# A change to a kernel

A Trainium2 kernel in raw Bass. Each change is traced through the code before it is run; then its result is given, and at the end why.

## The inputs

From the reference program:

~~~python
D_MODEL = 1024
BATCH = 1
SEQ = 256
DEPTH = 1
HEAD_DIM = 64
N_HEADS_TOTAL = D_MODEL // HEAD_DIM
N_HEADS_MOBA = N_HEADS_TOTAL // 2
N_HEADS_SWA = N_HEADS_TOTAL - N_HEADS_MOBA
N_KV_SWA = 2
GQA_GROUP = N_HEADS_SWA // N_KV_SWA
MIX_WIDTH = N_HEADS_TOTAL * HEAD_DIM
MOBA_BLOCK = 256
MOBA_TOPK = 3
MOBA_QCHUNK = 16
SWA_WINDOW = 128
N_BUCKETS = 32
MAX_DISTANCE = 128
D_FF = 4 * D_MODEL
EPS = 1e-6
W_A = N_HEADS_MOBA * HEAD_DIM
W_QB = N_HEADS_SWA * HEAD_DIM
W_KVB = N_KV_SWA * HEAD_DIM
D_IN = 3 * W_A + W_QB + 2 * W_KVB
MIX_WIDTH_2 = 256
CONV_K = 3
GMLP_GROUPS = 4
GMLP_CHUNK = 128
SB_HEADS = MIX_WIDTH_2 // HEAD_DIM
FOX_HEADS = MIX_WIDTH_2 // HEAD_DIM
Q_BLOCK = 128
N_BRANCH = 4
FFN_HIDDEN = -(-8 * D_MODEL // (3 * 256)) * 256
IN_SPLIT_SIZES = (MIX_WIDTH_2, MIX_WIDTH_2, MIX_WIDTH_2, 2 * MIX_WIDTH_2, MIX_WIDTH_2, MIX_WIDTH_2, MIX_WIDTH_2,
                  MIX_WIDTH_2, MIX_WIDTH_2, MIX_WIDTH_2, FOX_HEADS, N_BRANCH * D_MODEL)
def setup_inputs(seed=0):
    out = dict(first_inputs(seed))
    for name, value in second_inputs(seed + 1).items():
        if name != "x":
            out[name + "_2"] = value
    return out
def setup_inputs(seed=0):
    import zlib
    import numpy as np
    out = dict(_drawn_inputs(seed))
    spreads = {}
    factors = {'sinks': 6.327,
     'b1': 5.465,
     'b2': 8.0,
     'gmlp_ln_g_2': 6.344,
     'gmlp_ln_b_2': 26.21,
     'fox_q_norm_g_2': 8.0,
     'fox_k_norm_g_2': 8.0,
     'b_spatial_2': 3.483,
     'norm_ffn_g_2': 3.115}
    for name, (base, spread) in spreads.items():
        noise = np.random.default_rng([zlib.crc32(name.encode()), seed]).standard_normal(out[name].shape)
        drawn = base * np.exp(spread * noise) if base else spread * noise
        out[name] = __import__('jax').numpy.asarray(drawn.astype(out[name].dtype))
    for name, factor in factors.items():
        out[name] = (out[name] * factor).astype(out[name].dtype)
    return out
~~~

## The kernel

This version passes the check below. Parts that the changes do not touch are left out, as marked.

~~~python
import numpy as np
import concourse.bass as bass
from concourse import mybir
from contextlib import ExitStack
P = 128
ROWS = 256
RT = ROWS // P
D = 1024
KT = D // P
HD = 64
SCALE = HD ** -0.5
EPS = 1e-6
NEG = -1e30
BIG = 3e38
N_HEADS = 16
N_MOBA = 8
N_KV = 2
WINDOW = 128
N_BUCKETS = 32
MAX_DISTANCE = 128
W_A = N_MOBA * HD
W_KV = N_KV * HD
D_IN = 3 * W_A + (N_HEADS - N_MOBA) * HD + 2 * W_KV
D_FF = 4 * D
MIX = 256
FF2 = 2816
N_BRANCH = 4
UNIT = 1024
RING = 4
FIRST_RING = 6
AHEAD = 3
DIST = 384
WMASK_ROW = 64
COPIES = 16
AUG = 36
C_CB, C_CC, C_CX, C_UV = 0, MIX, 2 * MIX, 3 * MIX
C_SBQ, C_SBK, C_SBV = 5 * MIX, 6 * MIX, 7 * MIX
C_FXQ, C_FXK, C_FXV, C_F = 8 * MIX, 9 * MIX, 10 * MIX, 11 * MIX
C_GATE = C_F + 4
V_N0, V_N2, V_C, V_EARLY = 0, 8, 16, 24
V_B1, V_NMIX, V_NFFN, V_CONV, V_GQ, V_GK, V_BSP, V_ROWS = 24, 56, 64, 72, 78, 79, 80, 84
C_SH1, C_SC1, C_G1, C_SH2, C_SC2, C_G2 = range(6)
M_SH1, M_SC1, M_SH2, M_SC2 = 0, 8, 16, 24
U_PROJ1 = 0
U_OUT1 = U_PROJ1 + D_IN // P
U_UP1 = U_OUT1 + KT
U_DOWN1 = U_UP1 + D_FF // P
U_PROJ2 = U_DOWN1 + D_FF // P
U_GB = U_PROJ2 + 22
U_OUT2 = U_GB + N_BRANCH * (KT + 2)
U_UP2 = U_OUT2 + KT
U_DOWN2 = U_UP2 + 2 * FF2 // P
U_END = U_DOWN2 + FF2 // P
ADA_FIRST = 2 * KT
ADA_UNITS = 5 * KT
def ada_after(u):
    return {5: 1, 6: 1, 7: 1, 8: 1, 9: 1, 10: 1, 11: 1, 12: 1, 13: 1, 14: 1, 15: 1, 16: 1, 17: 2, 18: 2, 19: 2, 20: 3, 21: 3}.get(u, 0)
def ada_units_after(u):
    first = ADA_FIRST + sum(ada_after(v) for v in range(u))
    return list(range(first, first + ada_after(u)))
def first_stream():
    order = [("ada", i) for i in range(ADA_FIRST)]
    i = ADA_FIRST
    for u in range(U_UP1):
        order.append(("w", u))
        order += [("ada", i + j) for j in range(ada_after(u))]
        i += ada_after(u)
    assert i == ADA_UNITS
    return order
BIAS_AFTER = [5, 17]
STREAM = first_stream()
PLACE = {item: place for place, item in enumerate(STREAM)}
def raw_place(u):
    if u < U_UP1:
        place = PLACE[("w", u)]
        return place % FIRST_RING, place // FIRST_RING + 1
    return u % RING, (u - U_UP1) // RING + 1
PROJ_SLOTS = {0: [12, 13], 1: [14], 2: [15, 16], 3: [17]}
OUT_SLOT = 5
SPLIT_SLOTS = {0: [15, 16], 1: [17], 2: [18], 4: [19], 6: [20], 8: [21], 10: [22], 12: [23], 14: [24], 16: [25], 17: [26]}
# ... lines 81 to 84 left out
N_IN1, N_Y1, N_FF1, N_Y2, N_MIX, N_FF2 = range(6)
RSTD_ORDER = [(N_IN1, 0), (N_IN1, 1), (N_Y1, 0), (N_FF1, 0), (N_Y1, 1), (N_FF1, 1),
              (N_Y2, 0), (N_MIX, 0), (N_Y2, 1), (N_MIX, 1), (N_FF2, 0), (N_FF2, 1)]
SQUARE_ORDER = [(n, r) for n in (N_IN1, N_FF1, N_MIX, N_FF2) for r in range(RT)]
X_PROJ1, X_UP1, X_PROJ2, X_OUT2, X_UP2 = range(5)
X_COUNT = RT * KT
PE_STEPS = {
# ... lines 92 to 97 left out
ACT_STEPS = {
# ... lines 99 to 102 left out
DVE_STEPS = {
# ... lines 104 to 108 left out
def steps_at(table, i):
    return [item for item, unit in table.items() if unit == i]
def build_program(nc, a):
    f32, f32r = mybir.dt.float32, mybir.dt.float32r
    ACT = mybir.ActivationFunctionType
    ALU = mybir.AluOpType
    AX = mybir.AxisListType
# ... lines 116 to 130 left out
    bias_dram = nc.dram_tensor("bias_by_distance", [N_HEADS, COPIES, DIST], f32, kind="Internal").ap()
    ctx = ExitStack()
    with ctx:
        def sb(name, shape, dt=f32, scope=ctx):
            return scope.enter_context(nc.sbuf_tensor(name, shape, dt))
        def sem(name):
            return ctx.enter_context(nc.semaphore(name))
# ... lines 138 to 141 left out
        xT = sb("xT", [P, KT, 2 * ROWS], f32r)
        x_eps = sb("x_rows", [P, RT, D + 16])[:, :, 0:D + 1]
        x = x_eps[:, :, 0:D]
        xr = sb("rows_tmp", [P, RT, D])
# ... lines 146 to 151 left out
        vT = sb("vT", [P, V_ROWS])
# ... lines 153 to 156 left out
        G1 = sb("G1", [P, D])
# ... lines 158 to 182 left out
        rstd = sb("rstd", [P, 6, RT])
# ... lines 184 to 228 left out
        acc = [ctx.enter_context(nc.psum_tensor(f"acc{i}", [P, 512], f32)) for i in range(4)]
        aux = [ctx.enter_context(nc.psum_tensor(f"aux{i}", [P, 512], f32)) for i in range(4)]
        first_full = [sem(f"first_full{i}") for i in range(FIRST_RING)]
        raw_full = [sem(f"raw_full{i}") for i in range(RING)]
        rounded, split_ready, unit_done, rows_ready = sem("rounded"), sem("split_ready"), sem("unit_done"), sem("rows_ready")
# ... lines 234 to 238 left out
        vec2_loaded, gain_loaded = sem("vec2_loaded"), sem("gain_loaded")
# ... lines 240 to 246 left out
        ss_ready, rstd_ready, normed, resid = sem("ss_ready"), sem("rstd_ready"), sem("normed"), sem("resid")
        nt_ready, tmpT_done, xT_ready = sem("nt_ready"), sem("tmpT_done"), sem("xT_ready")
# ... lines 249 to 269 left out
        dve_step, pool_step = sem("dve_step"), sem("pool_step")
        out_ready, out_done = sem("out_ready"), sem("out_done")
        block = ctx.enter_context(nc.Block())
        def slot_of(u):
            return u % RING
        def raw_slot(r):
            return raw[:, r, :] if r < RING else raw_more[:, r - RING, :]
        def col_src(w, col):
            return w[:, :, col:col + P]
        def proj1_col(k):
            if k < 8:
                return k * P
            if 12 <= k < 16:
                return 3 * W_A + (k - 12) * P
            return 3 * W_A + 512 + (k - 16) * P
# ... lines 285 to 290 left out
        def _(sp):
            def full(k):
                return raw_full[k % RING]
            def slot8(k):
                return raw[:, k % RING, :].rearrange("p (t n) -> p t n", t=KT)
            def slot2(k):
                return raw[:, k % RING, :].rearrange("p (t n) -> p t n", t=2)
            def slot_free(place):
                if place >= FIRST_RING:
                    kind, i = STREAM[place - FIRST_RING]
                    sp.wait_ge(ada_used if kind == "ada" else split_ready, i + 1)
            def free(u):
                sp.wait_ge(split_ready, u - RING + 1)
            for place, (kind, k) in enumerate(STREAM):
# ... lines 305 to 330 left out
                if (kind, k) == ("w", U_OUT1):
                    sp.dma_start(G1[:, :], norm_gains[1].partition_broadcast(P)).then_inc(gain_loaded, 16)
                if (kind, k) == ("w", U_UP1 - 1):
                    for dst, src in [
# ... lines 335 to 341 left out
                        sp.dma_start(dst, src).then_inc(late_loaded, 16)
                    sp.wait_ge(g2_used, 1)
                    sp.dma_start(G2[0:1, :], a["b_ada"][:, D * C_G2:]).then_inc(g2_full, 16)
            sp.wait_ge(ada_used, ADA_UNITS)
            with sp.Fori(0, D_FF // P // RING) as i:
                for k in range(RING):
                    free(U_UP1 + RING * i + k)
                    sp.dma_start(slot8(U_UP1 + k), w1[:, :, bass.ds(RING * P * i + P * k, P)]).then_inc(full(U_UP1 + k), 16)
            sp.dma_start(xr[:, 1, :], norm_gains[3].partition_broadcast(P)).then_inc(gain2_loaded, 16)
            with sp.Fori(0, D_FF // P // RING) as i:
                for k in range(RING):
                    free(U_DOWN1 + RING * i + k)
                    sp.dma_start(raw[:, slot_of(U_DOWN1 + k), :], w2[bass.ds(RING * P * i + P * k, P), :])\
                        .then_inc(full(U_DOWN1 + k), 16)
            for k, (form, col, g) in enumerate(PROJ2):
                free(U_PROJ2 + k)
                if form == "narrow":
                    sp.dma_start(slot2(U_PROJ2 + k), w_in2[:, 2 * g:2 * g + 2, col:col + 512]).then_inc(full(U_PROJ2 + k), 16)
                else:
                    sp.dma_start(slot8(U_PROJ2 + k), col_src(w_in2, col)).then_inc(full(U_PROJ2 + k), 16)
            for n in range(N_BRANCH):
                u0 = U_GB + n * (KT + 2)
                for k in range(KT + 2):
                    free(u0 + k)
                    if k < KT:
                        src = w_in2_rows[P * k:P * (k + 1), C_GATE + D * n:C_GATE + D * (n + 1)]
                    else:
                        src = w_branch[n, P * (k - KT):P * (k - KT + 1), :]
                    sp.dma_start(raw[:, slot_of(u0 + k), :], src).then_inc(full(u0 + k), 16)
            for k in range(KT):
                free(U_OUT2 + k)
                sp.dma_start(raw[:, slot_of(U_OUT2 + k), :], w_out2[P * k:P * (k + 1), :]).then_inc(full(U_OUT2 + k), 16)
            with sp.Fori(0, FF2 // P // 2) as i:
                for k in range(RING):
                    free(U_UP2 + RING * i + k)
                    sp.dma_start(slot8(U_UP2 + k), w_up2[:, :, bass.ds(2 * P * i + FF2 * (k % 2) + P * (k // 2), P)])\
                        .then_inc(full(U_UP2 + k), 16)
            for k in range(FF2 // P):
                free(U_DOWN2 + k)
# ... lines 381 to 387 left out
        def _(pool):
            steps = [0]
            def link(ins):
                steps[0] += 1
                ins.then_inc(pool_step, 1)
                pool.wait_ge(pool_step, steps[0])
            def rsqrt(out, tmp, in_, scale, n, done):
                link(nc.gpsimd.tensor_scalar(tmp, in_, scale, EPS, ALU.mult, ALU.add))
                nc.gpsimd.tensor_tensor(out, tmp, mhalf[:, 0:n], ALU.pow).then_inc(done, 1)
# ... lines 397 to 423 left out
            def norm_rstd(n, r):
                mean = ss[:, n, r, 0:1]
                if n in (N_Y1, N_Y2):
                    mean = ms[:, n, r:r + 1]
                    squared = 4 * (N_Y1, N_Y2).index(n) + 2 * r
                    pool.wait_ge(bank_squared, squared + 1)
                    link(nc.gpsimd.tensor_scalar(mean, ss[:, n, r, 0:1], 1.0, EPS, ALU.mult, ALU.add))
                    pool.wait_ge(bank_squared, squared + 2)
                    link(nc.gpsimd.tensor_tensor(mean, mean, ss[:, n, r, 1:2], ALU.add))
                else:
                    pool.wait_ge(ss_ready, SQUARE_ORDER.index((n, r)) + 1)
                nc.gpsimd.tensor_tensor(rstd[:, n, r:r + 1], mean, mhalf[:, 0:1], ALU.pow).then_inc(rstd_ready, 1)
# ... lines 436 to 477 left out
        def _(act):
            A = nc.scalar.activation
            def round_unit(full, raw_unit, wait_full, wait_free, s):
                act.wait_ge(full, wait_full)
                if wait_free is not None:
                    act.wait_ge(unit_done, wait_free)
                A(wh[:, s, :], raw_unit, ACT.Copy).then_inc(rounded, 1)
            def round_static(u):
                if u < U_END:
                    r, count = raw_place(u)
                    full = (first_full if u < U_UP1 else raw_full)[r]
                    round_unit(full, raw_slot(r), 16 * count, u - RING + 1 if u >= RING else None, slot_of(u))
            def round_looped(u0, i, k):
                s, count = raw_place(u0 + k)
                round_unit(raw_full[s], raw_slot(s), 16 * count + 16 * i, u0 + k - RING + 1 + RING * i, s)
            junk = [t[:, 0:D + 1] for t in (act_all, val_all)]
            def square_rows(n, r):
                A(junk[r if n == N_IN1 else 1], x_eps[:, r, :], ACT.Square, scale=D ** -0.5, accum_out=ss[:, n, r, 0:1]).then_inc(ss_ready, 1)
            def square_banks(n, r, rows, u_last):
                for c in range(2):
                    g = 2 * r + c
                    if g < 3:
                        act.wait_ge(rows_ready, 3 * rows + g + 1)
                    else:
                        act.wait_ge(unit_done, u_last + 1)
                    A(junk[0][:, 512 * c:512 * (c + 1)], acc[g][:, :], ACT.Square, scale=D ** -0.5, accum_out=ss[:, n, r, c:c + 1])\
                        .then_inc(bank_squared, 1)
            def from_transposed(t, r, kts, scale, bias=None):
                for kt in kts:
                    if kt % 4 == 0:
                        act.wait_ge(nt_ready, 4 * t + 2 * r + kt // 4 + 1)
                    if kt >= 4:
                        act.wait_ge(xT_ready, X_COUNT * t + (4 if r == 0 else KT + 2 * ((kt - 4) // 2 + 1)))
                    elif t > 0:
                        act.wait_ge(xT_ready, X_COUNT * t)
                    src = aux[2 * r + kt // 4][:, P * (kt % 4):P * (kt % 4 + 1)]
                    kw = {} if bias is None else {"bias": bias[:, kt:kt + 1]}
                    A(tmpT[:, kt % 4, P * r:P * (r + 1)], src, ACT.Identity, scale=scale[:, kt:kt + 1], **kw).then_inc(tmpT_done, 1)
            def from_transposed_plain(t, r):
                for half in range(2):
                    act.wait_ge(nt_ready, 4 * t + 2 * r + half + 1)
                    act.wait_ge(xT_ready, X_COUNT * t + (KT * r + 4 if half else 0))
                    A(tmpT[:, :, P * r:P * (r + 1)], aux[2 * r + half][:, :].rearrange("p (t n) -> p t n", t=4), ACT.Copy)\
                        .then_inc(tmpT_done, 4)
            def from_transposed_both(t, scale, bias, units):
                for kt in range(KT):
                    if kt % 2 == 0:
                        act.wait_ge(nt_ready, 4 * t + kt // 2 + 1)
                    if kt >= 4:
                        act.wait_ge(xT_ready, X_COUNT * t + 4 * ((kt - 4) // 2 + 1))
                    A(tmpT[:, kt % 4, :], aux[kt // 2][:, ROWS * (kt % 2):ROWS * (kt % 2) + ROWS], ACT.Identity,
                      scale=scale[:, kt:kt + 1], bias=bias[:, kt:kt + 1]).then_inc(tmpT_done, 2)
                    if kt in units:
                        round_static(units[kt])
# ... lines 532 to 535 left out
            act.wait_ge(vec_ready, 1)
            A(cT[:, :], vT[:, V_C:V_C + KT], ACT.Silu).then_inc(c_ready, 1)
            act.wait_ge(ada_zeroed2, 3)
            act.dma_start(ada_sum[0:1, 2 * D:], a["b_ada"][:, 2 * D:5 * D]).then_inc(ada_bias2, 16)
            act.wait_ge(relw_made, 2)
            for dst, src in [
                (relw[0:N_BUCKETS, :], a["rel_bias"]),
                (onehot[:, :], a["bucket_onehot"]),
                (sinks[:, :], a["sinks"][0].partition_broadcast(P)),
            ]:
                act.dma_start(dst, src).then_inc(misc_loaded, 16)
            late = [(V_B1, 32, a["b1"][0].rearrange("(t p) -> t p", p=P)),
                    (V_NMIX, KT, a["norm_mix_g_2"][0].rearrange("(t p) -> t p", p=P)),
                    (V_NFFN, KT, a["norm_ffn_g_2"][0].rearrange("(t p) -> t p", p=P)),
                    (V_CONV, 6, a["w_conv_2"][0].rearrange("j (t p) -> (j t) p", p=P)),
                    (V_BSP, 4, a["b_spatial_2"][0])]
            for row, n, src in late:
                act.dma_start(vrows2[row - V_EARLY:row - V_EARLY + n, :], src).then_inc(vec2_loaded, 16)
            for row, src in ((V_GQ, a["fox_q_norm_g_2"]), (V_GK, a["fox_k_norm_g_2"])):
                for half in range(2):
                    act.dma_start(vrows2[row - V_EARLY:row - V_EARLY + 1, HD * half:HD * (half + 1)], src).then_inc(vec2_loaded, 16)
            for r in range(RT):
                act.wait_ge(x_loaded, 16 * RT)
                square_rows(N_IN1, r)
            act.wait_ge(dist_done, 1)
            A(dist_rows[:, :], aux[1][0:N_HEADS, 0:DIST], ACT.Copy).then_inc(dist_copied, 1)
            act.wait_ge(dist_copied, 1)
            act.dma_start(bias_dram, dist_rows[:, :].unsqueeze(1).to_broadcast([N_HEADS, COPIES, DIST])).then_inc(dist_stored, 16)
            for r in range(RT):
                act.wait_ge(rstd_ready, r + 1)
                A(xr[:, r, :], x[:, r, :], ACT.Copy, scale=rstd[:, N_IN1, r:r + 1]).then_inc(normed, 1)
            act.wait_ge(vec_cols, 2)
            A(vT[:, V_EARLY:], aux[2][:, 0:V_ROWS - V_EARLY], ACT.Copy).then_inc(vec_ready, 1)
            for kt in range(KT):
                act.wait_ge(mod_psum, kt // 4 + 1)
# ... lines 571 to 595 left out
            def exp_head(h):
                for r in range(RT):
                    act.wait_ge(scored, 2 * h + r + 1)
                    lo, n = (0, 128) if r == 0 else (129, 256)
                    if N_MOBA <= h < N_HEADS:
                        n += 1
                    if r == 0 and h >= 2:
                        act.wait_ge(pt_psum, h - 1 if h < N_HEADS else h)
                    b = h % 2 if h < N_HEADS else 1
                    A(probs[:, b, lo:lo + n], logits[:, b, lo:lo + n], ACT.Exp, bias=nmax[:, h, r:r + 1], scale=-1.0,
                      accum_out=lsum[:, h, r:r + 1]).then_inc(exped, 1)
            def scale_head(h):
                b = h % 2
                act.wait_ge(sums_inverted, h + 1)
                A(probs[:, b, 0:128], probs[:, b, 0:128], ACT.Copy, scale=rsum[:, h, 0:1])
                A(probs[:, b, 129:385], probs[:, b, 129:385], ACT.Copy, scale=rsum[:, h, 1:2]).then_inc(p_scaled, 1)
            def copy_probsT(h):
                b = h % 2 if h < N_HEADS else 1
                act.wait_ge(pt_psum, h + 1)
                if h >= 2:
                    act.wait_ge(pv_done, h - 1 if h < N_HEADS else h)
                src = aux[2] if h < N_HEADS else aux[1]
                A(probsT[:, b, :], src[:, 0:384], ACT.Copy).then_inc(pt_copied, 1)
# ... lines 619 to 634 left out
            def gain_rows(g):
                for half in range(2):
                    act.wait_ge(g_psum, 2 * g + half + 1)
                    A((G1, G2)[g][:, 512 * half:512 * (half + 1)], aux[half][:, :], ACT.Copy).then_inc(g_ready, 1)
# ... lines 639 to 651 left out
            with act.Fori(0, D_FF // P // RING) as i:
                for k in range(RING):
# ... lines 654 to 659 left out
                    if k == 1:
                        act.wait_ge(g2_used, i + 1)
                        act.dma_start(xr[:, 0, :], w_ada_rows[bass.ds(P * i, P), D * C_G2:]).then_inc(g2_full, 16)
            with act.Fori(0, D_FF // P // RING - 1) as i:
                for k in range(RING):
# ... lines 665 to 667 left out
            act.wait_ge(ws_psum, 1)
            A(wspT[:, :, :], aux[2][:, :].rearrange("p (g t) -> p g t", g=4), ACT.Copy).then_inc(ws_copied, 1)
            act.wait_ge(late_loaded, 16 * 6)
            A(wfh[:, :, :], wf[:, :, :], ACT.Copy).then_inc(wf_split, 1)
            square_banks(N_Y2, 0, ROWS_DOWN1, U_PROJ2 - 1)
            round_static(U_PROJ2)
            act.wait_ge(resid, 3)
            square_rows(N_MIX, 0)
            round_static(U_PROJ2 + 1)
            square_banks(N_Y2, 1, ROWS_DOWN1, U_PROJ2 - 1)
            round_static(U_PROJ2 + 2)
            nmix = vT[:, V_NMIX:V_NMIX + KT]
            from_transposed(X_PROJ2, 0, range(KT), nmix)
            act.wait_ge(resid, 4)
            square_rows(N_MIX, 1)
            round_static(U_PROJ2 + 3)
            from_transposed(X_PROJ2, 1, range(KT), nmix)
            for k in range(22):
                if k >= 1:
                    round_static(U_PROJ2 + k + AHEAD)
                act.wait_ge(unit_done, U_PROJ2 + k + 1)
                if k == 3:
                    for r in range(RT):
                        A(gu[:, r, :], acc[r][:, :], ACT.Gelu_apprx_tanh).then_inc(acc_free, 1)
                elif 4 <= k < 6:
                    A(sbT[:, k - 4, :], acc[k - 2][:, 0:ROWS], ACT.Copy, scale=SCALE).then_inc(acc_free, 1)
                elif 6 <= k < 8:
                    A(sbT[:, k - 4, :], acc[k - 6][:, 0:ROWS], ACT.Copy).then_inc(acc_free, 1)
                elif k == 11:
                    for r in range(RT):
                        A(svq[:, r, :], acc[2 + r][:, :], ACT.Copy).then_inc(acc_free, 1)
                elif k == 15:
                    for r in range(RT):
                        A(fkv[:, r, :], acc[r][:, :], ACT.Copy).then_inc(acc_free, 1)
                elif 16 <= k < 20:
                    A(cbc[:, k - 16, :], acc[(2, 3, 0, 1)[k - 16]][:, 0:ROWS], ACT.Copy).then_inc(acc_free, 1)
            def softplus_parts(h):
                act.wait_ge(z_psum, h + 1)
                buf = logits[:, 0, 0:384]
                if h >= 1:
                    act.wait_ge(w_exped, h)
                A(buf, aux[0][:, 0:384], ACT.Abs).then_inc(z_abs, 1)
                act.wait_ge(z_abs, h + 1)
                A(buf, buf, ACT.Exp, scale=-1.0).then_inc(z_exp, 1)
                act.wait_ge(z_exp, h + 1)
                A(buf, buf, ACT.Ln, bias=1.0).then_inc(z_ln, 1)
# ... lines 714 to 769 left out
            from_transposed_plain(X_OUT2, 0)
            round_static(U_OUT2 + AHEAD)
            from_transposed_plain(X_OUT2, 1)
            for k in range(RING, KT):
                round_static(U_OUT2 + k)
            act.wait_ge(resid, 5)
            square_rows(N_FF2, 0)
            for k in range(AHEAD):
                round_static(U_UP2 + k)
            nffn = vT[:, V_NFFN:V_NFFN + KT]
            from_transposed(X_UP2, 0, range(4), nffn)
            act.wait_ge(resid, 6)
            square_rows(N_FF2, 1)
            from_transposed(X_UP2, 0, range(4, KT), nffn)
            from_transposed(X_UP2, 1, range(KT), nffn)
            with act.Fori(0, FF2 // P // 2) as i:
                for k in range(RING):
                    round_looped(U_UP2 + AHEAD, i, k)
                    act.wait_ge(unit_done, U_UP2 + k + 1 + RING * i)
                    act.wait_ge(hid_ready, RING + D_FF // P + 2 * i + k // 2 - 1)
                    A(act_t[:, k, :], acc[k][:, ROWS:], ACT.Copy).then_inc(part_copied, 1)
                    if k % 2 == 1:
                        act.wait_ge(acc_free, F_PROJ2 + RING * i + k)
                        A(act_t[:, k - 1, :], val_t[:, k - 1, :], ACT.Silu).then_inc(silu_done, 1)
# ... lines 794 to 796 left out
        def _(dve):
            V = nc.vector
            steps = [0]
            def link(ins):
                steps[0] += 1
                ins.then_inc(dve_step, 1)
                dve.wait_ge(dve_step, steps[0])
            def low_unit(wait, r, s):
                dve.wait_ge(rounded, wait)
                V.tensor_tensor(wl[:, s, :], raw_slot(r), wh[:, s, :].bitcast(f32), ALU.subtract).then_inc(split_ready, 1)
            def low_static(u):
                if u < U_END:
                    low_unit(u + 1, raw_place(u)[0], slot_of(u))
            def split(dst, src, done):
                link(V.tensor_copy(dst[:, 0:ROWS], src))
                V.tensor_tensor(dst[:, ROWS:], src, dst[:, 0:ROWS].bitcast(f32), ALU.subtract).then_inc(done, 1)
            def normalise(n, r):
                dve.wait_ge(rstd_ready, RSTD_ORDER.index((n, r)) + 1)
                V.tensor_scalar(xr[:, r, :], x[:, r, :], rstd[:, n, r:r + 1], None, ALU.mult).then_inc(normed, 1)
            def split_columns(t, r, kts, n):
                for kt in kts[::n]:
                    dve.wait_ge(tmpT_done, X_COUNT * t + KT * r + kt + n)
                    src = tmpT[:, kt % 4:kt % 4 + n, P * r:P * (r + 1)]
                    hi, lo = (xT[:, kt:kt + n, o + P * r:o + P * (r + 1)] for o in (0, ROWS))
                    link(V.tensor_copy(hi, src))
                    V.tensor_tensor(lo, src, hi.bitcast(f32), ALU.subtract).then_inc(xT_ready, n)
            def split_both(t, units):
                for kt in range(0, KT, 2):
                    dve.wait_ge(tmpT_done, X_COUNT * t + 2 * kt + 4)
                    src, dst = tmpT[:, kt % 4:kt % 4 + 2, :], xT[:, kt:kt + 2, :]
                    link(V.tensor_copy(dst[:, :, 0:ROWS], src))
                    V.tensor_tensor(dst[:, :, ROWS:], src, dst[:, :, 0:ROWS].bitcast(f32), ALU.subtract).then_inc(xT_ready, 4)
                    if kt + 1 in units:
                        low_static(units[kt + 1])
            def gated(n, r, c, gain):
                dve.wait_ge(bank_squared, 4 * (N_Y1, N_Y2).index(n) + 2 * r + c + 1)
                cols = slice(512 * c, 512 * (c + 1))
                ins = V.tensor_tensor(xr[:, r, cols], acc[2 * r + c][:, :], gain[:, cols], ALU.mult)
                if c == 1:
                    link(ins)
            def gated_residual(n, r):
                dve.wait_ge(rstd_ready, RSTD_ORDER.index((n, r)) + 1)
                V.scalar_tensor_tensor(out=x[:, r, :], in0=xr[:, r, :], scalar=rstd[:, n, r:r + 1], in1=x[:, r, :],
                                       op0=ALU.mult, op1=ALU.add).then_inc(resid, 1)
            def plain_residual(r, rows, u_last, half_done=None):
                for c in range(2):
                    g = 2 * r + c
                    if g < 3:
                        dve.wait_ge(rows_ready, 3 * rows + g + 1)
                    else:
                        dve.wait_ge(unit_done, u_last + 1)
                    xs = x[:, r, 512 * c:512 * (c + 1)]
                    ins = V.tensor_tensor(xs, acc[g][:, :], xs, ALU.add)
                    if half_done is not None:
                        ins.then_inc(half_done, 1)
                    elif c == 1:
                        ins.then_inc(resid, 1)
            V.memset(ada_sum[:, D * C_SH1:D * (C_SH1 + 1)], 0.0).then_inc(ada_zeroed, 1)
            V.memset(val_t[:, :, :], 0.0).then_inc(hid_ready, RING)
            dve.wait_ge(vec_cols, 1)
            V.tensor_copy(vT[:, 0:V_EARLY], aux[0][:, 0:V_EARLY]).then_inc(vec_ready, 1)
            dve.wait_ge(c_ready, 1)
            dve.wait_ge(ada_bias, 16)
            def ada(i):
                chunk, kt = divmod(i, KT)
                place = PLACE[("ada", i)]
                dve.wait_ge(first_full[place % FIRST_RING], 16 * (place // FIRST_RING + 1))
                if i >= 1:
                    dve.wait_ge(ada_used, i)
                sums = ada_sum[:, D * chunk:D * (chunk + 1)]
                V.scalar_tensor_tensor(out=sums, in0=raw_slot(place % FIRST_RING), scalar=cT[:, kt:kt + 1], in1=sums,
                                       op0=ALU.mult, op1=ALU.add).then_inc(ada_used, 1)
            for i in range(ADA_FIRST):
                ada(i)
            def sum_columns(dst, banks, count, halves=(0, 1)):
                for half in halves:
                    dve.wait_ge(mod_psum, count + half + 1)
                    V.reduce_sum(dst[:, 4 * half:4 * half + 4], banks[half][:, :].rearrange("p (t n) -> p t n", t=4),
                                 axis=AX.X).then_inc(mod_summed, 1)
# ... lines 876 to 901 left out
            def scale_head(h):
                dve.wait_ge(exped, 2 * h + 2)
                link(V.reciprocal(rsum[:, h, :], lsum[:, h, :]))
                V.tensor_scalar(probs[:, 1, 0:128], probs[:, 1, 0:128], rsum[:, h, 0:1], None, ALU.mult)
                V.tensor_scalar(probs[:, 1, 129:385], probs[:, 1, 129:385], rsum[:, h, 1:2], None, ALU.mult).then_inc(p_scaled, 1)
# ... lines 907 to 951 left out
            with dve.Fori(0, D_FF // P // RING) as i:
                for k in range(RING):
# ... lines 954 to 958 left out
                    V.tensor_tensor(hid[:, RING * i + k, ROWS:], val_t[:, k, :], hid[:, RING * i + k, 0:ROWS].bitcast(f32),
                                    ALU.subtract).then_inc(hid_ready, 1)
                dve.wait_ge(g2_full, 16 * i + 32)
                dve.wait_ge(g2_used, i + 1)
                V.scalar_tensor_tensor(out=G2[:, :], in0=xr[:, 0, :], scalar=cT[:, bass.ds(i, 1)], in1=G2[:, :],
                                       op0=ALU.mult, op1=ALU.add).then_inc(g2_used, 1)
            with dve.Fori(0, D_FF // P // RING - 1) as i:
                for k in range(RING):
                    low_unit(U_DOWN1 + AHEAD + k + 1 + RING * i, slot_of(U_DOWN1 + AHEAD + k), slot_of(U_DOWN1 + AHEAD + k))
            dve.wait_ge(wf_split, 1)
            V.tensor_tensor(wfl[:, :, :], wf[:, :, :], wfh[:, :, :].bitcast(f32), ALU.subtract).then_inc(wf_split, 1)
            V.tensor_scalar(gqs[:, :], vT[:, V_GQ:V_GQ + 1], SCALE, None, ALU.mult)
            dve.wait_ge(g_ready, 4)
            low_static(U_PROJ2 - 1)
            gated(N_Y2, 0, 0, G2)
            gated(N_Y2, 0, 1, G2)
            gated_residual(N_Y2, 0)
            low_static(U_PROJ2)
            normalise(N_MIX, 0)
            low_static(U_PROJ2 + 1)
            gated(N_Y2, 1, 0, G2)
            gated(N_Y2, 1, 1, G2)
            split_columns(X_PROJ2, 0, range(4), 2)
            gated_residual(N_Y2, 1)
            split_columns(X_PROJ2, 0, range(4, KT), 2)
            low_static(U_PROJ2 + 2)
            low_static(U_PROJ2 + 3)
            normalise(N_MIX, 1)
            split_columns(X_PROJ2, 1, range(KT), 2)
            V.memset(xcp[:, :, 0:2], 0.0)
            for k in range(22):
                if k >= 1:
                    low_static(U_PROJ2 + k + AHEAD)
                if k == 5:
                    for r in range(RT):
                        dve.wait_ge(acc_free, F_UP1 + r + 1)
                        link(V.bn_stats(bnst[:, r, :], gu[:, r, MIX:]))
                        V.bn_aggr(bnag[:, r, :], bnst[:, r, :]).then_inc(ln_stat, 1)
# ... lines 997 to 1031 left out
            def merge(n, r):
                dve.wait_ge(gated_out, 4 * n + 2 * r + 2)
                V.tensor_tensor(merged[:, r, :], merged[:, r, :], sig[:, r, :], ALU.add).then_inc(merged_ready, 2)
# ... lines 1035 to 1095 left out
            split_columns(X_OUT2, 0, range(4), 4)
            low_static(U_OUT2 + AHEAD - 1)
            merge(N_BRANCH - 1, 1)
            low_static(U_OUT2 + AHEAD)
            split_columns(X_OUT2, 0, range(4, KT), 4)
            split_columns(X_OUT2, 1, range(KT), 4)
            for k in range(RING, KT):
                low_static(U_OUT2 + k)
            plain_residual(0, ROWS_OUT2, U_UP2 - 1)
            normalise(N_FF2, 0)
            low_static(U_UP2)
            plain_residual(1, ROWS_OUT2, U_UP2 - 1)
            split_columns(X_UP2, 0, range(4), 4)
            normalise(N_FF2, 1)
            split_columns(X_UP2, 0, range(4, KT), 4)
            split_columns(X_UP2, 1, range(4), 2)
            low_static(U_UP2 + 1)
            split_columns(X_UP2, 1, range(4, KT), 2)
            low_static(U_UP2 + 2)
            with dve.Fori(0, FF2 // P // 2) as i:
                for k in range(RING):
                    low_unit(U_UP2 + AHEAD + k + 1 + RING * i, slot_of(U_UP2 + AHEAD + k), slot_of(U_UP2 + AHEAD + k))
                    dve.wait_ge(part_copied, RING * i + k + 1)
                    V.tensor_tensor(val_t[:, k, :], acc[k][:, 0:ROWS], act_t[:, k, :], ALU.add).then_inc(acc_free, 1)
                    if k % 2 == 1:
                        t = 2 * i + k // 2
                        dve.wait_ge(acc_free, F_PROJ2 + RING * i + k + 1)
                        dve.wait_ge(silu_done, t + 1)
                        V.tensor_tensor(val_t[:, k, :], val_t[:, k, :], act_t[:, k - 1, :], ALU.mult).then_inc(gate_up_done, 1)
                        dve.wait_ge(gate_up_done, t + 1)
                        V.tensor_copy(hid[:, t, 0:ROWS], val_t[:, k, :]).then_inc(hid_sq, 1)
                        dve.wait_ge(hid_sq, D_FF // P + t + 1)
                        V.tensor_tensor(hid[:, t, ROWS:], val_t[:, k, :], hid[:, t, 0:ROWS].bitcast(f32),
                                        ALU.subtract).then_inc(hid_ready, 1)
            for k in range(FF2 // P):
                low_static(U_DOWN2 + k + AHEAD)
# ... lines 1132 to 1134 left out
        def _(pe):
            mm = nc.tensor.matmul
            def transpose(out, in_, n=P):
                return mm(out, in_, ident[0:n, 0:n], start=True, stop=True, is_transpose=True)
            def col_unit(u, wait, bank, moving, waits=None):
                s = slot_of(u)
                pe.wait_ge(split_ready, wait)
                for kt in range(KT):
                    if waits is not None:
                        pe.wait_ge(xT_ready, waits(kt))
                    w = slice(P * kt, P * (kt + 1))
                    hi, lo = moving[:, kt, 0:ROWS], moving[:, kt, ROWS:]
                    mm(bank[:, 0:ROWS], wh[:, s, w], hi, start=(kt == 0), stop=False)
                    mm(bank[:, 0:ROWS], wh[:, s, w], lo, start=False, stop=False)
                    ins = mm(bank[:, 0:ROWS], wl[:, s, w], hi, start=False, stop=(kt == KT - 1))
                ins.then_inc(unit_done, 1)
            def both_unit(u, wait, bank, moving, waits=None):
                s = slot_of(u)
                pe.wait_ge(split_ready, wait)
                for kt in range(KT):
                    if waits is not None:
                        pe.wait_ge(xT_ready, waits(kt))
                    w = slice(P * kt, P * (kt + 1))
                    mm(bank[:, :], wh[:, s, w], moving[:, kt, :], start=(kt == 0), stop=False, skip_group_check=True)
                    ins = mm(bank[:, 0:ROWS], wl[:, s, w], moving[:, kt, 0:ROWS], start=False, stop=(kt == KT - 1),
                             skip_group_check=True)
                ins.then_inc(unit_done, 1)
            def three(bank, still, r, s, cols, first, last):
                hi, lo = still[:, P * r:P * (r + 1)], still[:, ROWS + P * r:ROWS + P * (r + 1)]
                mm(bank, hi, wh[:, s, cols], start=first, stop=False)
                mm(bank, hi, wl[:, s, cols], start=False, stop=False)
                return mm(bank, lo, wh[:, s, cols], start=False, stop=last)
            def narrow_half(u, g, bank, still, r):
                s = slot_of(u)
                pe.wait_ge(split_ready, u + 1)
                for j in range(2):
                    ins = three(bank[:, :], still[:, 2 * g + j, :], r, s, slice(512 * j, 512 * (j + 1)),
                                g == 0 and j == 0, g == 3 and j == 1)
                return ins
            def narrow_unit(u, g, banks, still):
                narrow_half(u, g, banks[0], still, 0)
                narrow_half(u, g, banks[1], still, 1).then_inc(unit_done, 1)
            def wide_half(u, still, r, first, last, bank_wait=None):
                s = slot_of(u)
                pe.wait_ge(split_ready, u + 1)
                for g in (2 * r, 2 * r + 1):
                    if bank_wait is not None:
                        pe.wait_ge(bank_wait[0], bank_wait[1] + g + 1)
                    ins = three(acc[g][:, :], still, r, s, slice(512 * (g % 2), 512 * (g % 2) + 512), first, last)
                    if last and g < 3:
                        ins.then_inc(rows_ready, 1)
                return ins
            def wide_unit(u, still, first, last, bank_wait=None):
                wide_half(u, still, 0, first, last, bank_wait)
                wide_half(u, still, 1, first, last, bank_wait).then_inc(unit_done, 1)
            def wide_rows(u0, still, ks, r, first, last):
                for k in ks:
                    ins = wide_half(u0 + k, still(k), r, k == first, k == last)
                    if r == RT - 1:
                        ins.then_inc(unit_done, 1)
            def to_columns(src, r, t, wait, count):
                pe.wait_ge(wait, count)
                for kt in range(KT):
                    ins = transpose(aux[2 * r + kt // 4][:, P * (kt % 4):P * (kt % 4 + 1)], src[:, r, P * kt:P * (kt + 1)])
                    if kt % 4 == 3:
                        ins.then_inc(nt_ready, 1)
            def to_columns_both(src, t, wait):
                for r in range(RT):
                    pe.wait_ge(wait, r + 1)
                    for kt in range(KT):
                        ins = transpose(aux[kt // 2][:, ROWS * (kt % 2) + P * r:ROWS * (kt % 2) + P * (r + 1)],
                                        src[:, r, P * kt:P * (kt + 1)])
                        if r == RT - 1 and kt % 2 == 1:
                            ins.then_inc(nt_ready, 1)
            def columns_ready(t):
                return lambda kt: X_COUNT * t + KT + 2 * (kt // 2) + 2
            def transpose_sums(chunk, banks):
                for t in range(KT):
                    lo = D * chunk + P * t
                    ins = transpose(banks[t // 4][:, P * (t % 4):P * (t % 4 + 1)], ada_sum[:, lo:lo + P])
                    if t % 4 == 3:
                        ins.then_inc(mod_psum, 1)
            def sums_to_rows(sums):
                for half in range(2):
                    mm(aux[half][:, :], ones[:, :], sums[:, 512 * half:512 * (half + 1)], start=True, stop=True).then_inc(g_psum, 1)
            def spin(bank, n):
                for _ in range(n):
                    mm(bank[:, 0:ROWS], ident[:, :], upper[:, 0:ROWS], start=True, stop=True)
            pe.wait_ge(consts_made, 1)
            pe.wait_ge(vec_loaded, 16 * 3)
            transpose(aux[0][:, 0:V_EARLY], vrows[:, :], V_EARLY).then_inc(vec_cols, 1)
            pe.wait_ge(misc_loaded, 16 * 3)
            mm(aux[1][0:N_HEADS, 0:DIST], relw[:, :], onehot[:, :], start=True, stop=True).then_inc(dist_done, 1)
            pe.wait_ge(vec2_loaded, 16 * 9)
            transpose(aux[2][:, 0:V_ROWS - V_EARLY], vrows2[:, :], V_ROWS - V_EARLY).then_inc(vec_cols, 1)
            pe.wait_ge(vec_ready, 2)
            pe.wait_ge(dist_copied, 1)
            to_columns_both(xr, X_PROJ1, normed)
            pe.wait_ge(consts_made, 4)
            pe.wait_ge(ada_used, KT)
            transpose_sums(C_SH1, acc[0:2])
            pe.wait_ge(ada_used, 2 * KT)
            transpose_sums(C_SC1, acc[2:4])
# ... lines 1238 to 1259 left out
            def head_operands(h):
                o = HD * (h % 2)
                if h < N_HEADS:
                    k = kT[o:o + HD, h // 2, :] if h < N_MOBA else kT[o:o + HD, 4 + (h - N_MOBA) // 4, :]
                    vc = HD * h if h < N_MOBA else W_A + HD * ((h - N_MOBA) // 4)
                    return qT[o:o + HD, h // 2, :], k, vall[:, :, vc:vc + HD], aux[h % 2], aux[2], aux[3]
                f = h - N_HEADS
                return (fT[o:o + HD, f // 2, :], fT[o:o + HD, 2 + f // 2, :], fkv[:, :, 256 + HD * f:256 + HD * (f + 1)],
                        aux[0], aux[1], aux[2])
# ... lines 1269 to 1282 left out
            def transpose_probs(h):
                b = h % 2 if h < N_HEADS else 1
                bank = head_operands(h)[4]
                pe.wait_ge(p_scaled, h + 1)
                if h >= 1:
                    pe.wait_ge(pt_copied, h)
                transpose(bank[:, 0:128], probs[:, b, 0:128])
                transpose(bank[:, 128:256], probs[:, b, 129:257])
                transpose(bank[:, 256:384], probs[:, b, 257:385]).then_inc(pt_psum, 1)
# ... lines 1292 to 1304 left out
            def weigh_pair(h):
                pe.wait_ge(pt_copied, h + 2)
                if h >= 2:
                    pe.wait_ge(mix_ready, h // 2)
                heads = [(HD * b, head_operands(h + b)[2], probsT[:, b, :]) for b in range(2)]
                for o, v, pT in heads:
                    mm(aux[3][o:o + HD, 0:ROWS], v[:, 0, :], pT[:, 0:ROWS], start=True, stop=False)
                for o, v, pT in heads:
                    mm(aux[3][o:o + HD, P:ROWS], v[:, 1, :], pT[:, ROWS:384], start=False, stop=True).then_inc(pv_done, 1)
            def out1_half(t, r):
                if t == 0 and r == 0:
                    pe.wait_ge(acc_free, F_PROJ1)
                pe.wait_ge(mix_ready, t + 1)
                ins = wide_half(U_OUT1 + t, xT[:, t, :], r, t == 0, t == KT - 1)
                if r == 1:
                    ins.then_inc(unit_done, 1)
# ... lines 1321 to 1537 left out
def bucket_table():
    dist = 255 - np.arange(DIST)
    n = np.maximum(dist, 0)
    exact = N_BUCKETS // 2
    large = exact + (np.log(np.maximum(n, 1).astype(np.float32) / exact) / np.float32(np.log(MAX_DISTANCE / exact))
                     * (N_BUCKETS - exact)).astype(np.int32)
    bucket = np.where(n < exact, n, np.minimum(large, N_BUCKETS - 1))
    t = np.zeros((WMASK_ROW + 1, DIST), np.float32)
    t[bucket, np.arange(DIST)] = 1.0
    t[N_BUCKETS, dist < 0] = NEG
    t[WMASK_ROW, dist >= WINDOW] = NEG
    return t
_INS = ["x", "c", "w_in", "w_out", "sinks", "rel_bias", "w_ada", "b_ada", "norm_gains", "w1", "b1", "w2", "b2",
# ... lines 1551 to 1553 left out
def kernel(**inputs):
# ... lines 1555 to 1558 left out
    for name in _INS:
        arr = np.ascontiguousarray(inputs[name])
        arrays["in_" + name] = arr
        aps[name] = nc.dram_tensor("in_" + name, arr.shape, mybir.dt.from_np(arr.dtype), kind="ExternalInput").ap()
    table = bucket_table()
    arrays["bucket_onehot"] = table
    aps["bucket_onehot"] = nc.dram_tensor("bucket_onehot", table.shape, mybir.dt.float32, kind="ExternalInput").ap()
    aps["out"] = nc.dram_tensor("out_rows", (1, ROWS, D), mybir.dt.float32, kind="ExternalOutput").ap()
# ... lines 1567 to 1570 left out
~~~

## The check

Each version is built for the chip and then run in the instruction-level simulator with its race detector on. The run must end, and the outputs must be finite and agree with the reference within bounds. A version can fail by a data race, a semaphore race, a deadlock, NaN or inf, wrong values, a read of memory that it has not written, or a refusal by the build. The simulator fills memory that was never written with NaN and refuses most reads of bytes that still belong to an earlier tile. The race detector takes semaphore waits and drains, with what follows from them, as order. Queue order serves between TensorE's matmuls and transposes, except in the row-tile case below; on another engine it does not order a compute instruction's write after an earlier compute instruction's read, whatever the distance. It also counts as data races, when nothing orders them, two engines on one PSUM bank and 32-partition quadrant, reads included; two matmuls from different row tiles of one tiling mode into one bank and quadrant; and two Pool instructions in which different Q7 cores both read or both write the same 16 partitions, the cores being counted from each operand's start partition. A wait on an engine's compute instruction covers its earlier compute instructions. Most reads of SBUF or PSUM bytes last written under another tensor's name are refused, padding included.

## Change 1, to the kernel above

~~~diff
--- before.py
+++ after.py
@@ -38,7 +38,7 @@
 C_FXQ, C_FXK, C_FXV, C_F = 8 * MIX, 9 * MIX, 10 * MIX, 11 * MIX
 C_GATE = C_F + 4
 V_N0, V_N2, V_C, V_EARLY = 0, 8, 16, 24
-V_B1, V_NMIX, V_NFFN, V_CONV, V_GQ, V_GK, V_BSP, V_ROWS = 24, 56, 64, 72, 78, 79, 80, 84
+V_B1, V_CONV, V_GQ, V_GK, V_BSP, V_ROWS = 24, 56, 62, 63, 64, 68
 C_SH1, C_SC1, C_G1, C_SH2, C_SC2, C_G2 = range(6)
 M_SH1, M_SC1, M_SH2, M_SC2 = 0, 8, 16, 24
 U_PROJ1 = 0
@@ -348,6 +348,8 @@
                     free(U_UP1 + RING * i + k)
                     sp.dma_start(slot8(U_UP1 + k), w1[:, :, bass.ds(RING * P * i + P * k, P)]).then_inc(full(U_UP1 + k), 16)
             sp.dma_start(xr[:, 1, :], norm_gains[3].partition_broadcast(P)).then_inc(gain2_loaded, 16)
+            sp.wait_ge(resid, RT)
+            sp.dma_start(G1[:, :], a["norm_mix_g_2"][0].partition_broadcast(P)).then_inc(gain_loaded, 16)
             with sp.Fori(0, D_FF // P // RING) as i:
                 for k in range(RING):
                     free(U_DOWN1 + RING * i + k)
@@ -368,6 +370,9 @@
                     else:
                         src = w_branch[n, P * (k - KT):P * (k - KT + 1), :]
                     sp.dma_start(raw[:, slot_of(u0 + k), :], src).then_inc(full(u0 + k), 16)
+                if n == 0:
+                    sp.wait_ge(normed, 3 * RT)
+                    sp.dma_start(G1[:, :], a["norm_ffn_g_2"][0].partition_broadcast(P)).then_inc(gain_loaded, 16)
             for k in range(KT):
                 free(U_OUT2 + k)
                 sp.dma_start(raw[:, slot_of(U_OUT2 + k), :], w_out2[P * k:P * (k + 1), :]).then_inc(full(U_OUT2 + k), 16)
@@ -513,6 +518,11 @@
                     src = aux[2 * r + kt // 4][:, P * (kt % 4):P * (kt % 4 + 1)]
                     kw = {} if bias is None else {"bias": bias[:, kt:kt + 1]}
                     A(tmpT[:, kt % 4, P * r:P * (r + 1)], src, ACT.Identity, scale=scale[:, kt:kt + 1], **kw).then_inc(tmpT_done, 1)
+            def high_columns(t, r):
+                for half in range(2):
+                    act.wait_ge(nt_ready, 4 * t + 2 * r + half + 1)
+                    A(xT[:, 4 * half:4 * half + 4, P * r:P * (r + 1)], aux[2 * r + half][:, :].rearrange("p (t n) -> p t n", t=4),
+                      ACT.Copy).then_inc(tmpT_done, 4)
             def from_transposed_plain(t, r):
                 for half in range(2):
                     act.wait_ge(nt_ready, 4 * t + 2 * r + half + 1)
@@ -545,8 +555,6 @@
             ]:
                 act.dma_start(dst, src).then_inc(misc_loaded, 16)
             late = [(V_B1, 32, a["b1"][0].rearrange("(t p) -> t p", p=P)),
-                    (V_NMIX, KT, a["norm_mix_g_2"][0].rearrange("(t p) -> t p", p=P)),
-                    (V_NFFN, KT, a["norm_ffn_g_2"][0].rearrange("(t p) -> t p", p=P)),
                     (V_CONV, 6, a["w_conv_2"][0].rearrange("j (t p) -> (j t) p", p=P)),
                     (V_BSP, 4, a["b_spatial_2"][0])]
             for row, n, src in late:
@@ -676,12 +684,11 @@
             round_static(U_PROJ2 + 1)
             square_banks(N_Y2, 1, ROWS_DOWN1, U_PROJ2 - 1)
             round_static(U_PROJ2 + 2)
-            nmix = vT[:, V_NMIX:V_NMIX + KT]
-            from_transposed(X_PROJ2, 0, range(KT), nmix)
+            high_columns(X_PROJ2, 0)
             act.wait_ge(resid, 4)
             square_rows(N_MIX, 1)
             round_static(U_PROJ2 + 3)
-            from_transposed(X_PROJ2, 1, range(KT), nmix)
+            high_columns(X_PROJ2, 1)
             for k in range(22):
                 if k >= 1:
                     round_static(U_PROJ2 + k + AHEAD)
@@ -776,12 +783,10 @@
             square_rows(N_FF2, 0)
             for k in range(AHEAD):
                 round_static(U_UP2 + k)
-            nffn = vT[:, V_NFFN:V_NFFN + KT]
-            from_transposed(X_UP2, 0, range(4), nffn)
+            high_columns(X_UP2, 0)
             act.wait_ge(resid, 6)
             square_rows(N_FF2, 1)
-            from_transposed(X_UP2, 0, range(4, KT), nffn)
-            from_transposed(X_UP2, 1, range(KT), nffn)
+            high_columns(X_UP2, 1)
             with act.Fori(0, FF2 // P // 2) as i:
                 for k in range(RING):
                     round_looped(U_UP2 + AHEAD, i, k)
@@ -813,6 +818,22 @@
             def normalise(n, r):
                 dve.wait_ge(rstd_ready, RSTD_ORDER.index((n, r)) + 1)
                 V.tensor_scalar(xr[:, r, :], x[:, r, :], rstd[:, n, r:r + 1], None, ALU.mult).then_inc(normed, 1)
+            def scaled_rows(r, count):
+                dve.wait_ge(gain_loaded, 16 * count)
+                link(V.tensor_tensor(xr[:, r, :], x[:, r, :], G1[:, :], ALU.mult))
+            def normalise_scaled(n, r):
+                dve.wait_ge(rstd_ready, RSTD_ORDER.index((n, r)) + 1)
+                V.tensor_scalar(xr[:, r, :], xr[:, r, :], rstd[:, n, r:r + 1], None, ALU.mult).then_inc(normed, 1)
+            def normalise_by_rows(n, r, count):
+                dve.wait_ge(gain_loaded, 16 * count)
+                dve.wait_ge(rstd_ready, RSTD_ORDER.index((n, r)) + 1)
+                V.scalar_tensor_tensor(out=xr[:, r, :], in0=x[:, r, :], scalar=rstd[:, n, r:r + 1], in1=G1[:, :],
+                                       op0=ALU.mult, op1=ALU.mult).then_inc(normed, 1)
+            def low_columns(t, r, half):
+                dve.wait_ge(tmpT_done, X_COUNT * t + KT * r + 4 * half + 4)
+                hi, lo = (xT[:, 4 * half:4 * half + 4, o + P * r:o + P * (r + 1)] for o in (0, ROWS))
+                V.tensor_tensor(lo, aux[2 * r + half][:, :].rearrange("p (t n) -> p t n", t=4), hi.bitcast(f32), ALU.subtract)\
+                    .then_inc(xT_ready, 4)
             def split_columns(t, r, kts, n):
                 for kt in kts[::n]:
                     dve.wait_ge(tmpT_done, X_COUNT * t + KT * r + kt + n)
@@ -974,17 +995,18 @@
             gated(N_Y2, 0, 1, G2)
             gated_residual(N_Y2, 0)
             low_static(U_PROJ2)
-            normalise(N_MIX, 0)
+            normalise_by_rows(N_MIX, 0, 2)
             low_static(U_PROJ2 + 1)
             gated(N_Y2, 1, 0, G2)
             gated(N_Y2, 1, 1, G2)
-            split_columns(X_PROJ2, 0, range(4), 2)
+            low_columns(X_PROJ2, 0, 0)
             gated_residual(N_Y2, 1)
-            split_columns(X_PROJ2, 0, range(4, KT), 2)
+            low_columns(X_PROJ2, 0, 1)
             low_static(U_PROJ2 + 2)
             low_static(U_PROJ2 + 3)
-            normalise(N_MIX, 1)
-            split_columns(X_PROJ2, 1, range(KT), 2)
+            normalise_by_rows(N_MIX, 1, 2)
+            low_columns(X_PROJ2, 1, 0)
+            low_columns(X_PROJ2, 1, 1)
             V.memset(xcp[:, :, 0:2], 0.0)
             for k in range(22):
                 if k >= 1:
@@ -1102,15 +1124,17 @@
             for k in range(RING, KT):
                 low_static(U_OUT2 + k)
             plain_residual(0, ROWS_OUT2, U_UP2 - 1)
-            normalise(N_FF2, 0)
+            scaled_rows(0, 3)
+            normalise_scaled(N_FF2, 0)
             low_static(U_UP2)
             plain_residual(1, ROWS_OUT2, U_UP2 - 1)
-            split_columns(X_UP2, 0, range(4), 4)
-            normalise(N_FF2, 1)
-            split_columns(X_UP2, 0, range(4, KT), 4)
-            split_columns(X_UP2, 1, range(4), 2)
+            scaled_rows(1, 3)
+            low_columns(X_UP2, 0, 0)
+            normalise_scaled(N_FF2, 1)
+            low_columns(X_UP2, 0, 1)
+            low_columns(X_UP2, 1, 0)
+            low_columns(X_UP2, 1, 1)
             low_static(U_UP2 + 1)
-            split_columns(X_UP2, 1, range(4, KT), 2)
             low_static(U_UP2 + 2)
             with dve.Fori(0, FF2 // P // 2) as i:
                 for k in range(RING):
@@ -1225,7 +1249,7 @@
             transpose(aux[0][:, 0:V_EARLY], vrows[:, :], V_EARLY).then_inc(vec_cols, 1)
             pe.wait_ge(misc_loaded, 16 * 3)
             mm(aux[1][0:N_HEADS, 0:DIST], relw[:, :], onehot[:, :], start=True, stop=True).then_inc(dist_done, 1)
-            pe.wait_ge(vec2_loaded, 16 * 9)
+            pe.wait_ge(vec2_loaded, 16 * 7)
             transpose(aux[2][:, 0:V_ROWS - V_EARLY], vrows2[:, :], V_ROWS - V_EARLY).then_inc(vec_cols, 1)
             pe.wait_ge(vec_ready, 2)
             pe.wait_ge(dist_copied, 1)
~~~

### Trace

1. Hunks in order.
 - Constants: V_NMIX and V_NFFN go; V_ROWS 84 becomes 68.
 - SP: waits `resid` 2, then a DMA of norm_mix_g_2 into G1 (`gain_loaded`). After branch 0 it waits `normed` 6, then a DMA of norm_ffn_g_2 into G1.
 - ACT: `high_columns` writes xT from aux[2r+half] and increments `tmpT_done`; the `late` list loses two loads; both `from_transposed` uses (X_PROJ2, X_UP2) become `high_columns`.
 - DVE: new `scaled_rows`, `normalise_scaled`, `normalise_by_rows` (x, xr, G1, rstd) and `low_columns` (aux, xT, `xT_ready`). The N_MIX and N_FF2 sequences use them, and `low_static(U_UP2 + 1)` moves behind the last low columns.
 - PE: `vec2_loaded` wait 16*9 becomes 16*7.

2. Vector rows. V_B1 covers 24..55, V_CONV 56..61, V_GQ 62, V_GK 63, V_BSP 64..67, which ends at 68. The vrows2 rows are 0..43, all written: 32+6+1+1+4 = 44. The DMAs are three in `late` plus two rows times two halves, so 7, matching 16*7. The transpose and the copy into vT both use V_ROWS - V_EARLY = 44.

3. First new G1 load. Can it overwrite gains still being read? The last G1 readers before it are the N_Y1 `gated` calls, and each row's `gated_residual` then increments `resid`. Counts 1 and 2 are N_Y1, since ACT waits 3 and 4 for N_Y2. `sp.wait_ge(resid, RT)` therefore comes after those DVE reads. The lines of the first stage's G1 use are left out. The wait cannot block SP: the Fori in front of it already needs most of the up1 splits, which lie after N_Y1.

4. Second new G1 load. `normed` gets 2 from ACT for N_IN1, 2 for N_FF1 and 2 from `normalise_by_rows`. So `sp.wait_ge(normed, 3 * RT)` = 6 comes after both G1 reads and after both DVE waits for `gain_loaded` 32. The third DMA's increments can thus not meet the wait for 32, and DVE waits 48 for the last load. SP is in the branch units by then, past N_MIX, so nothing is circular.

5. Columns of X_PROJ2, t = 2. ACT adds 4 to `tmpT_done` per half: 36, 40, 44, 48. `low_columns` waits 32 + 8r + 4*half + 4, giving 36, 40, 44, 48. `xT_ready` goes to 36, 40, 44, 48. As printed, the helper `columns_ready` would ask 42, 42, 44, 44, 46, 46, 48, 48 for t = 2, met by 44 and 48; the calls that use it are left out. For t = 4 everything is shifted by 32. `from_transposed_plain(X_OUT2, 0)` begins with xT_ready 48, which the new code still reaches.

6. Do ACT and DVE meet on one PSUM bank? ACT reads aux[2r+half], and DVE reads that bank only after ACT's increment for it, while ACT moves to another bank. The next PE users likely follow waits on complete xT; the PE sequence with its `spin` calls is left out. Operands are legal: `low_columns` has one PSUM input and one SBUF input with an SBUF output, and ACT copies PSUM to f32r in SBUF. The low part is aux minus hi, over equal [128, 4, 128] shapes.

7. Can ACT's direct write to xT overtake older accesses? It waits `nt_ready`, raised by PE transposes that complete after PE's earlier matmuls. Those transposes waited for `normed`, a later DVE instruction than the DVE reads and writes of the previous xT contents. Ordered, for both t = 2 and t = 4.

8. N_MIX rows. `normalise_by_rows` reads x right after `gated_residual` wrote it. It waits `rstd_ready` at the N_MIX index. Pool raises that after `ss_ready`, and ACT's `square_rows(N_MIX, 0)` follows `act.wait_ge(resid, 3)`. The chain contains the completion of the x write, so the read after write is closed.

9. N_FF2 rows. The old sequence was `plain_residual(0, ...)` then `normalise(N_FF2, 0)`, whose `rstd_ready` wait carried the same chain through `act.wait_ge(resid, 5)`. The new one puts `scaled_rows(0, 3)` between. Its lines are `dve.wait_ge(gain_loaded, 16 * count)` and `link(V.tensor_tensor(xr[:, r, :], x[:, r, :], G1[:, :], ALU.mult))`. What orders its read of x[:, 0, 512:1024] after the write `V.tensor_tensor(xs, acc[g][:, :], xs, ALU.add)` at c = 1?

10. That write has only `ins.then_inc(resid, 1)`, giving resid 5. `half_done` is None, there is no `link`, and DVE does not wait for resid 5 before `scaled_rows`. `gain_loaded` 48 depends on a DMA issued after branch 0, long before out2's residual, so it says nothing about this add. The `link` inside `scaled_rows` waits after the multiply, too late for its own input. The c = 0 half is also uncovered: the c = 1 add waits only for PE's `rows_ready`.

11. Does queue order serve? The Trainium skill's VectorE page says the drain between Vector ops does not make a same-engine read after write safe; a semaphore is needed, and the tail of a just-written tile was measured stale. Here the write's last columns are read by the very next Vector instruction. Elsewhere this code uses `link` or a self-wait at such places, as with `gate_up_done` before the hid copy.

12. Row 1 repeats it: `plain_residual(1, ...)` then `scaled_rows(1, 3)`, with gain_loaded already at 48. The `rstd_ready` wait of `normalise_scaled` comes after the read.

13. Remaining: xr before `scaled_rows` was last read by the printed X_PROJ2 transposes, covered through `nt_ready` and `tmpT_done`. `normalise_scaled` in place reads xr behind the `link`. Moving `low_static(U_UP2 + 1)` later is harmless, since ACT rounds all three units before its high columns and PE needs xT first anyway.

14. Weighing: counts, G1 reloads, banks and xT handover close. The read of x in `scaled_rows` right behind the unlinked residual add has no wait on any schedule. The forecast is a data race on x between two Vector instructions in the N_FF2 step.

Verdict before the run: it fails with a data race (chance of passing: 6 in 100).

### Result

The version failed with a data race.

~~~text
RaceCondition: Single-core race (core 0)
READ(x_rows) without proper synchronization with prior op WRITE(x_rows) which is DVE instruction #555, but this READ is only synchronized with DVE instructions through #554.
Prior Instruction I-2749 : DVE TensorTensor wait:S[rows_ready]>=31 out=[dt.float32@x_rows_set:[[2080, 128], [1, 512]]] in=[dt.float32@acc0_set:[[512, 128], [1, 512]], dt.float32@x_rows_set:[[2080, 128], [1, 512]]] op=AluOpType.add 
Current Instruction I-2753 : DVE TensorTensor wait:S[gain_loaded]>=48 out=[dt.float32@rows_tmp_set:[[2048, 128], [1, 1024]]] in=[dt.float32@x_rows_set:[[2080, 128], [1, 1024]], dt.float32@G1_set:[[1024, 128], [1, 1024]]] op=AluOpType.mult  update:S[dve_step]++1
~~~

## Trying a fix

Steps 9 and 10 found it. I-2749, DVE #555, adds from acc0, so it is step 10's c = 0 half, and I-2753 is the multiply behind `gain_loaded` 48. The wait belongs in `scaled_rows`: `resid` 5 covers both halves, and 6 covers step 12's row 1.

~~~diff
--- before.py
+++ after.py
@@ -821,4 +821,5 @@
             def scaled_rows(r, count):
                 dve.wait_ge(gain_loaded, 16 * count)
+                dve.wait_ge(resid, 2 * RT + r + 1)
                 link(V.tensor_tensor(xr[:, r, :], x[:, r, :], G1[:, :], ALU.mult))
             def normalise_scaled(n, r):
~~~

The wait asks `resid` 5 for row 0 and 6 for row 1, raised by each row's c = 1 add, and covers the c = 0 add too. The vector engine has issued that add already, so nothing blocks, and the increment to 6 follows the wait for 5. The risk left is a hidden fault in the new PSUM reads of `low_columns` against PE lines left out; the printed handovers close, so passing is likely. Chance of passing: 87 in 100.

The patched version passed the check.

The run confirms that ordering behind `resid` 5 and 6 clears the reported race and that no second fault shows in the simulator; the patched version was not run on a chip. It cures the fault, since the wait is a real completion count. The forecast's "the printed handovers close" still leaned on PE lines left out.

## Why change 1 failed

The deciding rule comes from the check: semaphore waits and drains make order, and a wait on an engine's compute instruction covers its earlier compute instructions. So the count raised by a row's second add covers the first add as well. Before the change, `normalise(N_FF2, 0)` read x behind `rstd_ready`, reached through `act.wait_ge(resid, 5)`, `ss_ready` and Pool.

The Trainium skill's VectorE page asks for a semaphore at a same-engine read after write. Its stale tail was measured when the next op read that tail, and one intervening op removed the effect. Here the multiply starts at column 0, so actual harm on a chip is unclear.

The trace in hindsight. The forecast was right. Steps 9 and 10 decided it: the write that the message names is the c = 0 add, which step 10 adds as an afterthought; the c = 1 add that step 9 put first is equally unordered but not named.

Step 13 is false in "the printed X_PROJ2 transposes": only the `to_columns` helper is printed, and the last transposes of xr before `scaled_rows` are those of X_OUT2, where `merged` is xr; their calls are left out. Step 8 is inexact in "right after": in row 0 `low_static(U_PROJ2)` stands between the write and the read, and in row 1 more does.

Steps 3, 4, 5, 6, 7 and 13 rest partly on left-out lines: the N_Y1 and N_FF1 code and PE's later sequence, the calls that use `columns_ready` included. The patched version keeps the G1 reloads, the xT handover and their counts unchanged and passes, which settles those doubts for the simulator.

To carry over. When a new Vector instruction is put between a producer and the wait that used to cover its first reader, check that the waits and drains ahead of the new reader, with what follows from them, cover the completion of every producing Vector instruction, or of a later Vector instruction.
